# A change to a kernel

A Trainium2 kernel in Tile. Each change is traced through the code before it is run; then its result is given, and at the end why.

## The inputs

From the reference program:

~~~python
D_MODEL = 2048
BATCH = 1
SEQ = 256
DEPTH = 1
GLA_HEADS = 4
GLA_DK = D_MODEL // 16
GLA_DV = D_MODEL // 8
GLA_GATE_RANK = 16
GLA_GATE_TAU = 16.0
GLA_CHUNK = 64
CONV_WIDTH = 4
NSA_HEADS = 8
NSA_KV_HEADS = 2
NSA_GROUP = NSA_HEADS // NSA_KV_HEADS
NSA_HEAD_DIM = 128
CMP_BLOCK = 32
CMP_STRIDE = 16
CMP_HIDDEN = 128
SEL_BLOCK = 64
SEL_TOPK = 16
WINDOW = 512
Q_BLOCK = 128
D_FF = -(-8 * D_MODEL // (3 * 256)) * 256
EPS = 1e-6
NEG = -1e30
GLA_QK = GLA_HEADS * GLA_DK
GLA_VW = GLA_HEADS * GLA_DV
GLA_QKV = 2 * GLA_QK + GLA_VW
NSA_QW = NSA_HEADS * NSA_HEAD_DIM
NSA_KVW = NSA_KV_HEADS * NSA_HEAD_DIM
MIX_WIDTH = GLA_VW + NSA_QW
PROJ_SIZES = (GLA_QKV, GLA_GATE_RANK, GLA_VW, NSA_QW, NSA_KVW, NSA_KVW, NSA_KVW, NSA_KVW, NSA_KVW, NSA_KVW, 3 * NSA_HEADS)
PROJ_WIDTH = sum(PROJ_SIZES)
kernel_name = 'hybrid_gla_nsa_block'
_drawn_inputs = setup_inputs
def setup_inputs(seed: int = 0) -> dict:
    key = jax.random.key(seed)
    ks = jax.random.split(key, 22)
    def dense(k, shape, fan_in):
        return jax.random.normal(k, shape, jnp.float32) * fan_in ** -0.5
    def gain(k, d):
        return 1.0 + 0.02 * jax.random.normal(k, (DEPTH, d), jnp.float32)
    dh = NSA_HEAD_DIM
    return {
        'x': jax.random.normal(ks[0], (BATCH, SEQ, D_MODEL), jnp.float32),
        'attn_norm_g': gain(ks[1], D_MODEL),
        'w_in': dense(ks[2], (DEPTH, D_MODEL, PROJ_WIDTH), D_MODEL),
        'gla_conv_w': dense(ks[3], (DEPTH, CONV_WIDTH, GLA_QKV), CONV_WIDTH),
        'gla_gate_w2': dense(ks[4], (DEPTH, GLA_GATE_RANK, GLA_QK), GLA_GATE_RANK),
        'gla_gate_b': 0.02 * jax.random.normal(ks[5], (DEPTH, GLA_QK), jnp.float32),
        'gla_norm_g': gain(ks[6], GLA_DV),
        'nsa_q_norm_g': gain(ks[7], dh),
        'nsa_kc_norm_g': gain(ks[8], dh),
        'nsa_ks_norm_g': gain(ks[9], dh),
        'nsa_kw_norm_g': gain(ks[10], dh),
        'cmp_k_pos': 0.1 * jax.random.normal(ks[11], (DEPTH, CMP_BLOCK, dh), jnp.float32),
        'cmp_k_w1': dense(ks[12], (DEPTH, CMP_BLOCK * dh, CMP_HIDDEN), CMP_BLOCK * dh),
        'cmp_k_w2': dense(ks[13], (DEPTH, CMP_HIDDEN, dh), CMP_HIDDEN),
        'cmp_v_pos': 0.1 * jax.random.normal(ks[14], (DEPTH, CMP_BLOCK, dh), jnp.float32),
        'cmp_v_w1': dense(ks[15], (DEPTH, CMP_BLOCK * dh, CMP_HIDDEN), CMP_BLOCK * dh),
        'cmp_v_w2': dense(ks[16], (DEPTH, CMP_HIDDEN, dh), CMP_HIDDEN),
        'w_out': dense(ks[17], (DEPTH, MIX_WIDTH, D_MODEL), MIX_WIDTH),
        'ffn_norm_g': gain(ks[18], D_MODEL),
        'w_gate': dense(ks[19], (DEPTH, D_MODEL, D_FF), D_MODEL),
        'w_up': dense(ks[20], (DEPTH, D_MODEL, D_FF), D_MODEL),
        'w_down': dense(ks[21], (DEPTH, D_FF, D_MODEL), D_FF),
    }
def setup_inputs(seed=0):
    import zlib
    import numpy as np
    out = dict(_drawn_inputs(seed))
    spreads = {}
    factors = {'attn_norm_g': 4.508,
     'gla_gate_w2': 4.034,
     'gla_gate_b': 187.674,
     'gla_norm_g': 6.426,
     'nsa_q_norm_g': 8.0,
     'nsa_kc_norm_g': 200.0,
     'nsa_ks_norm_g': 8.0,
     'nsa_kw_norm_g': 8.0,
     'cmp_k_pos': 8.0,
     'ffn_norm_g': 13.061,
     'cmp_v_pos': 8.0}
    for name, (base, spread) in spreads.items():
        noise = np.random.default_rng([zlib.crc32(name.encode()), seed]).standard_normal(out[name].shape)
        drawn = base * np.exp(spread * noise) if base else spread * noise
        out[name] = __import__('jax').numpy.asarray(drawn.astype(out[name].dtype))
    for name, factor in factors.items():
        out[name] = (out[name] * factor).astype(out[name].dtype)
    return out
~~~

## The kernel

This version passes the check below. Parts that the changes do not touch are left out, as marked.

~~~python
from contextlib import ExitStack, nullcontext
import concourse.bass as bass
import concourse.tile as tile
from concourse import mybir
from concourse._compat import with_exitstack
from concourse.masks import make_identity
F32 = mybir.dt.float32
F32R = mybir.dt.float32r
BF16 = mybir.dt.bfloat16
AF = mybir.ActivationFunctionType
ALU = mybir.AluOpType
AX = mybir.AxisListType
P = 128
S = 256
NT = S // P
D = 2048
KT = D // P
DFF = 5632
FB = 512
NFB = DFF // FB
EPS = 1e-6
NEG = -1e30
ISQ = 128.0 ** -0.5
NCMP = 15
TAU = 16.0
WARM = (3, 2, 1)
LINE = 256
LEVELS = (1, 2, 4, 8, 16, 32, 64)
MASKED = LEVELS[1:]
M_UP, M_LOW = len(MASKED), len(MASKED) + 1
C_LR, C_GO, C_NQ, C_KC, C_KS, C_KW, C_NG = 2048, 2064, 3088, 4112, 4624, 5136, 5648
@with_exitstack
def kernel_body(
    ctx: ExitStack, tc: tile.TileContext, x, attn_norm_g, w_in, conv_w, gate_w2, gate_b, gla_norm_g,
    q_g, kc_g, ks_g, kw_g, k_pos, k_w1, k_w2, v_pos, v_w1, v_w2, w_out, ffn_norm_g, w_gate, w_up, w_down,
    out,
):
    nc = tc.nc
    act, mm = nc.scalar.activation, nc.tensor.matmul
    TT, TS, STT = nc.vector.tensor_tensor, nc.vector.tensor_scalar, nc.vector.scalar_tensor_tensor
    kp = ctx.enter_context(tc.tile_pool(name="kp", bufs=1))
    gp = ctx.enter_context(tc.tile_pool(name="gp", bufs=1))
    pp = ctx.enter_context(tc.tile_pool(name="pp", bufs=8, space=bass.MemoryType.PSUM))
    dp = ctx.enter_context(tc.tile_pool(name="dp", bufs=1, space=bass.MemoryType.DRAM))
    cp = tc.alloc_tile_pool(name="cp", bufs=1)
    s1p = tc.alloc_tile_pool(name="s1p", bufs=1)
    s2p = tc.alloc_tile_pool(name="s2p", bufs=1)
    wp = tc.alloc_tile_pool(name="wp", bufs=2)
    n_tiles = [0]
    def slot(pool, tag, bufs, align=None):
        def f(shape, dt=F32):
            n_tiles[0] += 1
            return pool.tile([P] + list(shape), dt, tag=tag, bufs=bufs, name=f"{tag}_{n_tiles[0]}", align_bytes=align)
        return f
    gx = slot(s2p, "gx", 2, LINE)
    g4, g2, g1, small = slot(gp, "g4", 22, LINE), slot(s2p, "g2", 13), slot(s1p, "g1", 7), slot(s1p, "sm", 12)
    def bank():
        n_tiles[0] += 1
        return pp.tile([P, 512], F32, tag="bank", name=f"bank_{n_tiles[0]}")
    def behind(op):
        return tc.issue_after(op.ins) if op is not None else nullcontext()
    def f32(t):
        return t.bitcast(F32)
    urgent, later, background = [], [], []
    asleep = {}
    def side():
        for task in urgent:
            asleep[task] = max(asleep.get(task, 0) - 1, 0)
        for queue in (urgent, later):
            while True:
                task = next((t for t in (urgent if queue is urgent else later[:1]) if not asleep.get(t)), None)
                if task is None:
                    break
                try:
                    asleep[task] = next(task) or 0
                    return
                except StopIteration:
                    queue.remove(task)
    def drain(queue):
        while queue:
            for _ in queue.pop(0):
                pass
    def drive(mains, pace):
        credit = 0.0
        for m in mains:
            for units in m:
                count[0] += units
                if background and 0 < rate[0] <= count[0]:
                    count[0] = 0
                    if next(background[0], None) is None:
                        background.pop(0)
                credit += units
                while credit >= pace:
                    side()
                    credit -= pace
    count, rate = [0], [0]
    last = {}
    def weight(tag, nk, w, bufs, dt=F32R):
        n_tiles[0] += 1
        if tag == "raw":
            t = wp.tile([P, 4 * 536], dt, tag=tag, bufs=bufs, name=f"{tag}_{n_tiles[0]}")
            return t[:, :nk * w].rearrange("p (k w) -> p k w", w=w)
        line = LINE // 4
        t = wp.tile([P, 2, 9 * line], dt, tag=tag, bufs=bufs, name=f"{tag}_{n_tiles[0]}", align_bytes=LINE)
        return t[:, :nk, :w]
    def load(src, nk, w):
        r = weight("raw", nk, w, 3, F32)
        last["dma"] = nc.sync.dma_start(r, src)
        return r
    def split(r, nk, w, k0=0, fine=False):
        res = []
        for k in range(k0, nk, 2):
            h, o = weight("hi", 2, w, 4), weight("lo", 2, w, 4)
            for i, n in ((0, 1), (1, 1)) if fine else ((0, 2),):
                act(h[:, i:i + n], r[:, k + i:k + i + n], AF.Copy)
                last["d"] = TT(o[:, i:i + n], r[:, k + i:k + i + n], f32(h[:, i:i + n]), ALU.subtract)
            res += [(h[:, 0], o[:, 0]), (h[:, 1], o[:, 1])]
        return res
    def fetch(mat, k0, nk, c0, w):
        return load(mat[k0 * P:(k0 + nk) * P, c0:c0 + w].rearrange("(k p) w -> p k w", p=P), nk, w)
    xv = x.rearrange("(t p) d -> p t d", p=P)
    NQ = 4
    def load_x(q):
        xt = g4([NT, 512])
        nc.sync.dma_start(xt, xv[:, :, q * 512:(q + 1) * 512])
        return xt
    def small_loads():
        nc.sync.dma_start(rows[0:16, :], ffn_norm_g.rearrange("o (c p) -> (o c) p", p=P))
        for i, a in enumerate((q_g, kc_g, ks_g, kw_g)):
            nc.sync.dma_start(rows[16 + i:17 + i, :], a)
        nc.sync.dma_start(rows2[0:64, :], conv_w.rearrange("o i (c p) -> (o i c) p", p=P))
        nc.sync.dma_start(rows2[64:96, :], k_pos[0])
        nc.sync.dma_start(rows2[96:128, :], v_pos[0])
        nc.sync.dma_start(w2b[0:16, :], gate_w2[0])
        nc.sync.dma_start(w2b[16:17, :], gate_b)
        nc.sync.dma_start(gng, gla_norm_g.to_broadcast([P, 256]))
        nc.sync.dma_start(cw2[:, 0, :], k_w2[0])
        nc.sync.dma_start(cw2[:, 1, :], v_w2[0])
    wi = w_in[0]
    W0 = 528
    rows0, rows, rows2 = g1([P]), g1([P]), g1([P])
    w2b = cp.tile([P, 512], F32, name="w2b")
    gng = cp.tile([P, 256], F32, name="gng")
    cw2 = cp.tile([P, 2, P], F32, name="cw2")
    x_sb, first = [g4([NT, 512])], [weight("raw", 4, W0, 3, F32)]
    for c in range(2):
        k = slice(2 * c, 2 * c + 2)
        nc.sync.dma_start(x_sb[0][:, :, c * 256:(c + 1) * 256], xv[:, :, c * 256:(c + 1) * 256])
        if c == 0:
            nc.scalar.dma_start(rows0[0:16, :], attn_norm_g.rearrange("o (c p) -> (o c) p", p=P))
            for i in range(2):
                nc.scalar.dma_start(first[0][:, i], wi[i * P:(i + 1) * P, C_LR:C_LR + W0])
        else:
            nc.sync.dma_start(first[0][:, k], wi[2 * P:4 * P, C_LR:C_LR + W0].rearrange("(k p) w -> p k w", p=P))
    x_sb.append(load_x(1))
    first.append(weight("raw", 4, W0, 3, F32))
    for c in range(2):
        last["dma"] = nc.sync.dma_start(
            first[1][:, 2 * c:2 * c + 2], wi[(4 + 2 * c) * P:(6 + 2 * c) * P, C_LR:C_LR + W0].rearrange("(k p) w -> p k w", p=P))
    x_sb += [load_x(2), load_x(3)]
    warm = g1([2, P])
    nc.vector.memset(warm, 0.0)
    act(g1([P]), warm[:, 0, :], AF.Silu)
    wb = bank()
    def warm_up(n):
        for _ in range(n):
            mm(wb[:, :256], warm[:, 0, :], warm, start=True, stop=True)
    warm_up(WARM[0])
    ident = kp.tile([P, P], F32, name="ident")
    make_identity(nc, ident)
    mhalf = kp.tile([P, 16], F32, name="mhalf")
    nc.gpsimd.memset(mhalf, -0.5)
    def transpose(o, i, n=P):
        return nc.tensor.transpose(o, i, ident[:n, :n])
    def rsqrt_(o, i):
        nc.gpsimd.tensor_tensor(o, i, mhalf[:i.shape[0], :i.shape[1]], ALU.pow)
    done = set()
    cols = kp.tile([P, 164], F32, name="cols")
    pc = bank()
    have_rows = transpose(pc[:, 0:16], rows0[:16, :], 16)
    have_cols = nc.vector.tensor_copy(cols[:, 0:16], pc[:, 0:16])
    ag, fg, gains = cols[:, 0:16], cols[:, 16:32], cols[:, 32:36]
    cw = cols[:, 36:100].rearrange("p (i c) -> p i c", i=4)
    pos = cols[:, 100:164].rearrange("p (w j) -> p w j", w=2)
    kgain = cp.tile([P, 3], F32, name="kgain")
    def cols_rest():
        for _ in range(8):
            yield
        nc.gpsimd.memset(w2b, 0.0)
        with behind(last["dma"]):
            small_loads()
        for _ in range(20):
            yield
        pc = bank()
        transpose(pc[:, 0:P], rows2)
        transpose(pc[:, P:P + 20], rows[:20, :], 20)
        nc.vector.tensor_copy(cols[:, 36:164], pc[:, 0:P])
        nc.vector.tensor_copy(cols[:, 16:36], pc[:, P:P + 20])
        TS(kgain, gains[:, 1:4], gains[:, 0:1], None, ALU.mult)
        done.add("cols")
    def flip(src, q, gcol, hi, lo, pairs=range(2), between=None):
        for pair in pairs:
            p = bank()
            for j in range(2):
                k = 2 * pair + j
                for t in range(NT):
                    last["t"] = transpose(p[:, j * S + t * P:j * S + (t + 1) * P], src[:, t, k * P:(k + 1) * P])
                yield
            for group in ((0,), (1,)) if between else ((0, 1),):
                for part in range(2):
                    for j in group:
                        k = 2 * pair + j
                        g, v = gcol[:, 4 * q + k:4 * q + k + 1], p[:, j * S:(j + 1) * S]
                        if part == 0:
                            last["a"] = act(hi[:, k, :], v, AF.Copy, scale=g)
                        else:
                            last["d"] = STT(lo[:, k, :], v, g, f32(hi[:, k, :]), ALU.mult, ALU.subtract)
                if between:
                    between(group[0])
    def squares(src, q, ss):
        for t in range(NT):
            junk = g2([512])
            act(junk, src[:, t, :], AF.Square, accum_out=ss[:, t, q:q + 1])
    def rms(out, ss):
        ms = small([NT])
        nc.vector.tensor_reduce(ms, ss, AX.X, ALU.add)
        TS(ms, ms, 1.0 / D, EPS, ALU.mult, ALU.add)
        rsqrt_(out, ms)
    def chunk(banks, xh, xl, ws, first_, end, parts=((0, 512),), t_first=False, onto=False):
        order = [(k, t) for k in range(4) for t in range(NT)]
        if t_first:
            order.sort(key=lambda kt: kt[1])
        for k, t in order:
            wh, wl = ws[k]
            for i, (a, m) in enumerate(((xh, wh), (xh, wl), (xl, wh))):
                for (off, w), bk in zip(parts, banks):
                    last["mm"] = mm(
                        bk[t], a[:, k, t * P:(t + 1) * P], m[:, off:off + w],
                        start=(first_ and k == 0 and i == 0), stop=(end and k == 3 and i == 2), skip_group_check=onto)
                yield 2
    n_h, n_l = [], []
    first_rest = iter(())
    def proj(c0, evac, parts=((0, 512),), start=None):
        w = parts[-1][0] + parts[-1][1]
        banks = [[bank()[:, :pw] for _ in range(NT)] for _, pw in parts]
        ws = start(0) if start else None
        for q in range(NQ):
            if not start:
                ws = split(fetch(wi, 4 * q, 4, c0, w), 4, w)
            for i, u in enumerate(chunk(banks, n_h[q], n_l[q], ws, q == 0, q == 3, parts)):
                yield u
                if start and q == 0 and i == 5:
                    with behind(last["mm"]):
                        next(first_rest)
                if start and i == (12 if q == 0 else 6) and q < 3:
                    with behind(last["mm"] if q == 0 else None):
                        nxt = start(q + 1)
            if start and q < 3:
                ws = nxt
        evac(banks)
    ssx = cp.tile([P, NT, NQ], F32, name="ssx")
    rx = cp.tile([P, NT], F32, name="rx")
    rx2 = cp.tile([P, NT], F32, name="rx2")
# ... lines 264 to 266 left out
        def one(i):
            with behind(have_cols), behind(last["a"]), behind(last["d"]):
                last["a"] = act(h[:, i], r[:, i], AF.Copy)
                last["d"] = TT(o[:, i], r[:, i], f32(h[:, i]), ALU.subtract)
            res.append((h[:, i], o[:, i]))
# ... lines 272 to 276 left out
        for _ in turn:
# ... lines 278 to 281 left out
        for _ in flip(x_sb[0], 0, ag, hi, lo, (1,)):
# ... lines 283 to 286 left out
    def first_chunk(q):
        nonlocal first_rest
        hi, lo = g4([4, S], F32R), g4([4, S], F32R)
        n_h.append(hi)
        n_l.append(lo)
# ... lines 292 to 298 left out
        for _ in range(3):
# ... lines 300 to 302 left out
        for _ in turn:
# ... lines 304 to 312 left out
    lrT = cp.tile([P, S], F32, name="lrT")
    nc.gpsimd.memset(lrT, 1.0)
    gout = [g4([NT, 512]) for _ in range(2)]
    def ev_go(b):
        def f(banks):
            if b == 0:
                lr = small([NT, 16])
                for t in range(NT):
                    TS(lr[:, t, :], banks[0][t][:, 0:16], rx[:, t:t + 1], None, ALU.mult)
            for t in range(NT):
                at = 0
                for bk in banks:
                    src = bk[t][:, 16:] if b == 0 and at == 0 else bk[t]
                    n = src.shape[1]
                    act(gout[b][:, t, at:at + n], src, AF.Silu, scale=rx[:, t:t + 1])
                    at += n
            if b == 0:
                later.append(gla_gate(lr))
        return f
    lmask = cp.tile([P, len(MASKED) + 2, P], F32, name="lmask")
    cneg = cp.tile([P, 2, P], BF16, name="cneg")
    identb = cp.tile([P, P], BF16, name="identb")
    mneg = cp.tile([P, NT, NCMP], F32, name="mneg")
    mone = cp.tile([P, NT, NCMP], F32, name="mone")
    def affine(ap, pattern, base, cm, fill=0.0):
        nc.gpsimd.affine_select(
            out=ap, in_=ap, pattern=pattern, compare_op=ALU.is_ge, fill=fill, base=base, channel_multiplier=cm)
    def constants():
        nc.gpsimd.memset(lmask, 1.0)
        affine(lmask[:, M_UP, :], [[1, P]], -1, -1)
        affine(lmask[:, M_LOW, :], [[-1, P]], -1, 1)
        for li, l in enumerate(MASKED):
            nb = P // (2 * l)
            v = lmask[:, li, :].rearrange("p (b h i) -> p b h i", h=2, i=l)
            for half, row0 in ((1, 0), (0, l)):
                affine(v[:, :, half, :], [[-2 * l, nb], [0, l]], -row0, 1)
                affine(v[:, :, half, :], [[2 * l, nb], [0, l]], row0 + l - 1, -1)
        cnegf = g1([2, P])
        nc.gpsimd.memset(cnegf, 0.0)
        affine(cnegf, [[0, 2], [-1, P]], 0, 1, NEG)
        nc.vector.tensor_copy(cneg, cnegf)
        nc.vector.tensor_copy(identb, ident)
        nc.gpsimd.memset(mneg, 0.0)
        affine(mneg, [[P, NT], [-16, NCMP]], -31, 1, NEG)
        nc.gpsimd.memset(mone, 1.0)
        affine(mone, [[P, NT], [-16, NCMP]], -31, 1, 0.0)
    dec = {}
    def gla_gate(lr):
        dec["f"], dec["r"] = g4([4, S]), g4([4, S])
        nc.gpsimd.memset(dec["r"], 0.0)
        for _ in range(20):
            yield
# ... lines 365 to 370 left out
        for _ in range(24):
# ... lines 372 to 384 left out
        for _ in range(4):
# ... lines 386 to 390 left out
        yield
    kk, qq = (g4([2, 2, 2, P]) for _ in range(2))
    v_sb = [g4([1024]) for _ in range(NT)]
    def turn_pair(src, pair):
        p = bank()
        for j in range(2):
            for t in range(NT):
                c = (2 * pair + j) * P
                transpose(p[:, j * S + t * P:j * S + (t + 1) * P], src[:, t, c:c + P])
            yield
        return p.rearrange("p (j s) -> p j s", j=2)
    def scaled(banks):
        u = g4([NT, 512])
        for t in range(NT):
            act(u[:, t, :], banks[0][t], AF.Copy, scale=rx[:, t:t + 1])
        return u
    def conv(u, ct, dst):
        assert "cols" in done
        yield 24
        for pair in range(2):
            ps = yield from turn_pair(u, pair)
            y = g2([2, S])
            for c in range(2):
                ch = ct + 2 * pair + c
                act(y[:, c, :], ps[:, c, :], AF.Copy, scale=cw[:, 3, ch:ch + 1])
                for i in range(1, 4):
                    STT(y[:, c, i:], ps[:, c, :S - i], cw[:, 3 - i, ch:ch + 1], y[:, c, i:], ALU.mult, ALU.add)
            yield from dst(pair, y)
    def ev_conv(ct, dst):
        def f(banks):
            urgent.append(conv(scaled(banks), ct, dst))
        return f
    def to_qk(near, far):
        def f(pair, y):
            act(near[:, pair, 0 if near is kk else 1], y[:, :, 0:P], AF.Silu)
            act(far[:, pair, 0 if far is qq else 1], y[:, :, S - 1:P - 1:-1], AF.Silu)
            done.add((near is kk, pair))
            yield
        return f
    def to_v(b):
        def f(pair, y):
            v = g2([2, S])
            act(v[:, :, 0:P], y[:, :, 0:P], AF.Silu)
            act(v[:, :, P:], y[:, :, S - 1:P - 1:-1], AF.Silu)
            done.add(("v", 2 * b + pair))
            urgent.append(turn_v(2 * b + pair, v))
            yield
        return f
    def turn_v(pair, v):
        yield 26
        p = bank()
        for t in range(NT):
            for c in range(2):
                transpose(p[:, t * S + c * P:t * S + (c + 1) * P], v[:, c, t * P:(t + 1) * P])
            yield
        for t in range(NT):
            nc.scalar.copy(v_sb[t][:, pair * 2 * P:(pair + 1) * 2 * P], p[:, t * S:(t + 1) * S])
        v_ready.add(pair)
# ... lines 449 to 451 left out
    def gla_decay(hp, gap):
        e = dec[hp] = {}
        def cut(a, l):
            return a.rearrange("p b h (n r i) -> p (b h n) r i", r=2, i=l)
        def blocks(a):
            return a.rearrange("p (b n) i -> p b n i", b=2)
        f_, r_ = (dec[name].rearrange("p c s -> p (c s)").rearrange("p (g b h s) -> p g b h s", g=2, b=2, h=2)[:, hp] for name in "fr")
        k_, q_ = kk[:, hp], qq[:, hp]
        for l in LEVELS:
            e[l] = g2([2, 2, P])
            f, r, q, k, ev = (cut(a, l) for a in (f_, r_, q_, k_, e[l]))
            n = f.shape[1]
# ... lines 464 to 477 left out
            for _ in range(gap):
                yield
        off, first_g = g2([2, 2, P]), small([2, 1])
        e["off"] = off
        TS(first_g, f_[:, 0, :, 0:1], 1.0 / TAU, None, ALU.mult)
# ... lines 483 to 487 left out
    def gla_scores(h, res):
        e, hh, hp = dec[h // 2], h % 2, h // 2
        near, far = kk[:, hp, :, hh], qq[:, hp, :, hh]
        (sc0, sc1), (sc, sof) = ((t[:, 0], t[:, 1]) for t in (g1([2, P]), g1([2, P])))
        todo = [(near[:, 0], far[:, 1]), (far[:, 0], near[:, 1])]
        todo += [(e[l][:, 0, hh], e[l][:, 1, hh]) for l in LEVELS] + [(e["off"][:, 0, hh], e["off"][:, 1, hh])]
        def pick(to, m, src):
            nc.vector.copy_predicated(to, lmask[:, m, :].bitcast(mybir.dt.uint32), src)
        for at in range(0, len(todo), 4):
# ... lines 497 to 515 left out
    def gla_out(h, res):
# ... lines 517 to 524 left out
        yield
        ss = small([NT])
        for t in range(NT):
            junk = g1([256])
            act(junk, po[:, t * 256:(t + 1) * 256], AF.Square, scale=ISQ, accum_out=ss[:, t:t + 1])
        ro = small([NT])
        TS(ro, ss, 1.0 / 256, EPS, ALU.mult, ALU.add)
        rsqrt_(ro, ro)
        TS(ro, ro, ISQ, None, ALU.mult)
        y = g2([NT, 256])
        gv = slice((h % 2) * 256, (h % 2 + 1) * 256)
        for t in range(NT):
# ... lines 537 to 539 left out
    def gla_turn(h, y):
        yield 26
        if h % 2 == 0:
            m_h[h // 2], m_l[h // 2] = g4([4, S], F32R), g4([4, S], F32R)
        p = bank()
        for j in range(2):
            for t in range(NT):
                transpose(p[:, j * S + t * P:j * S + (t + 1) * P], y[:, t, j * P:(j + 1) * P])
            yield
        put_mix(h // 2, slice(2 * (h % 2), 2 * (h % 2) + 2), slice(0, S), p.rearrange("p (j s) -> p j s", j=2))
        done.add(("out", h))
    def in_parts(hi, lo, ps):
        act(hi, ps, AF.Copy)
        last["d"] = TT(lo, ps, f32(hi), ALU.subtract)
    def put_mix(i, js, ts, ps):
        in_parts(m_h[i][:, js, ts], m_l[i][:, js, ts], ps)
    def gla_mix():
        res = [{} for _ in range(4)]
        while not all((i, pair) in done for i in (False, True) for pair in range(2)) or not all(("v", i) in done for i in range(4)):
            yield
        yield from gla_decay(0, GAP0)
        for _ in range(6):
# ... lines 562 to 582 left out
    def ev_kc(banks):
        urgent.append(turn_kc(scaled(banks)))
    def turn_kc(u):
        yield 20
        st["uT"] = g4([2, 2, S])
        for pair in range(2):
            ps = yield from turn_pair(u, pair)
            nc.scalar.copy(st["uT"][:, pair], ps)
        later.insert(1 if later else 0, compress())
    def ev_kv(br):
        def f(banks):
            if br == 0:
                for name, shape in (("kh", [2, 2, S]), ("kl", [2, 2, S]), ("vh", [2, NT, S]), ("vl", [2, NT, S])):
                    st[name] = g4(shape, F32R)
            if br == 1:
                gate = st["gate"] = cp.tile([P, NT, 24], F32, name="gate")
            for t in range(NT):
# ... lines 600 to 604 left out
                if br == 1:
                    gt = small([24])
                    TS(gt, banks[1][t][:, S:], rx[:, t:t + 1], -1.0, ALU.mult, ALU.mult)
                    TS(gt, gt, 80.0, None, ALU.min)
# ... lines 609 to 612 left out
    def key_norm(br, t, ps):
        ss = small([2])
        for h in range(2):
            junk = g1([P])
            act(junk, ps[:, h * P:(h + 1) * P], AF.Square, accum_out=ss[:, h:h + 1])
        rk = small([2])
        TS(rk, ss, rx2[:, t:t + 1], 1.0 / 128, ALU.mult, ALU.mult)
        TS(rk, rk, EPS, None, ALU.add)
        rsqrt_(rk, rk)
        TS(rk, rk, rx[:, t:t + 1], None, ALU.mult)
        kk = g1([2, P])
        for h in range(2):
            TS(kk[:, h, :], ps[:, h * P:(h + 1) * P], rk[:, h:h + 1], None, ALU.mult)
        urgent.append(key_turn(br, t, kk))
    def key_turn(br, t, kk):
        yield 24
        p = bank()
        for h in range(2):
            transpose(p[:, h * P:(h + 1) * P], kk[:, h, :])
        yield
        g, pv = kgain[:, 1 + br:2 + br], p[:, :S].rearrange("p (h s) -> p h s", h=2)
        kh, kl = (st[name][:, br, :, t * P:(t + 1) * P] for name in ("kh", "kl"))
        act(kh, pv, AF.Copy, scale=g)
        STT(kl, pv, g, f32(kh), ALU.mult, ALU.subtract)
        done.add(("key", br, t))
    kcm = cp.tile([P, 2 * NCMP], F32, name="kcm")
    vcm = cp.tile([P, 2, P], F32R, name="vcm")
    N2 = 2 * NCMP
    G3, N3 = 32, 2 * 32 + NCMP
    def thrice(a):
        return a.unsqueeze(2).to_broadcast([P, a.shape[1], 3, NCMP])
    def groups(a):
        return a[:, :, :3 * G3].rearrange("p h (g n) -> p h g n", n=G3)[:, :, :, :NCMP]
    def compress():
        uT = st["uT"]
        def rows_of(i):
            res = []
            for j in range(2):
                to, j0 = g4([8, P]), (i % 2 * 2 + j) * 1024
                nc.gpsimd.dma_start(to, (k_w1, v_w1)[i // 2][0, j0:j0 + 1024, :].rearrange("(j p) h -> p j h", p=P))
                res.append(to)
            return res
        nxt = [rows_of(0), rows_of(1)]
        for w in range(2):
            ph = bank()
            nc.vector.memset(ph[:, :P], 0.0)
            for half in range(2):
                j0 = 16 * half
                r = nxt.pop(0)
                blk = g2([16, 2, NCMP])
                for h in range(2):
                    u = uT[:, w, h, j0:j0 + 240].rearrange("p (n j) -> p j n", j=16)
# ... lines 665 to 673 left out
                if w == 0:
                    nxt.append(rows_of(2 + half))
            hs = g1([P])
            nc.vector.tensor_copy(hs, ph[:, :P])
            for _ in range(10):
                yield
            pt = bank()
            transpose(pt[:, :P], hs)
            hid = g1([32])
            nc.vector.tensor_reduce(hid, pt[:, :P].rearrange("p (g m) -> p m g", g=4), AX.X, ALU.add)
            if w == 0:
                act(hid, hid, AF.Silu)
            else:
                hid3 = g2([2, P])
                nc.gpsimd.memset(hid3, 0.0)
                act(groups(hid3), thrice(hid[:, :N2].rearrange("p (h n) -> p h n", h=2)), AF.Silu)
            for _ in range(14):
                yield
            pk = bank()
            if w == 0:
                mm(pk[:N2, :P], hid[:, :N2], cw2[:, 0, :], start=True, stop=True)
                ss = small([1])
                junk = g1([P])
                act(junk[:N2], pk[:N2, :P], AF.Square, accum_out=ss[:N2])
                TS(ss[:N2], ss[:N2], 1.0 / 128, EPS, ALU.mult, ALU.add)
                rk = small([1])
                rsqrt_(rk[:N2], ss[:N2])
                kk = g1([P])
                TS(kk[:N2], pk[:N2, :P], rk[:N2], None, ALU.mult)
                for _ in range(25):
# ... lines 704 to 716 left out
    def ev_nq(kv):
        def f(banks):
            ss = small([NT, 4])
            q = g4([NT, 512])
            for t in range(NT):
                for j in range(4):
                    junk = g1([P])
                    act(junk, banks[0][t][:, j * P:(j + 1) * P], AF.Square, accum_out=ss[:, t, j:j + 1])
                nc.vector.tensor_copy(q[:, t, :], banks[0][t])
            s_ = sc[kv] = cp.tile([P, NT, 4], F32, name=f"sc{kv}")
# ... lines 727 to 734 left out
    def turn_q(kv, q):
        yield 26
        qf, qh, ql = g4([4, S]), g4([4, S], F32R), g4([4, S], F32R)
        for pair in range(2):
            js = slice(2 * pair, 2 * pair + 2)
            ps = yield from turn_pair(q, pair)
            in_parts(qh[:, js], ql[:, js], ps)
            nc.scalar.copy(qf[:, js], ps)
        nq[kv] = qf, qh, ql
    def nsa_scores(kv, t, res):
# ... lines 745 to 748 left out
        gv = st["gate"][:, t, 12 * kv:12 * kv + 12].rearrange("p (h b) -> p b h", b=3)
        pr = [g4([2, 2, ns]) for _ in range(2)] if t else [g4([4, 2, ns])]
        pr = [pr[j // 2][:, j % 2] if t else pr[0][:, j] for j in range(4)]
        mxs, nb, sums = small([4, 2]), small([4, 2]), small([4, 2])
        pc_ = bank()
        for j in range(4):
# ... lines 755 to 765 left out
            for b in range(2):
                act(pr[j][:, b, :], sv[:, b, :], AF.Exp, bias=nb[:, j, b:b + 1], scale=scv[:, j:j + 1],
                    accum_out=sums[:, j, b:b + 1])
        c = small([4, NCMP])
        TT(c, pc_[:, :4 * NCMP].rearrange("p (h n) -> p h n", h=4), scv.unsqueeze(2).to_broadcast([P, 4, NCMP]), ALU.mult)
        TT(c, c, mneg[:, t, :].unsqueeze(1).to_broadcast([P, 4, NCMP]), ALU.add)
        mx = small([4])
        nc.vector.tensor_reduce(mx, c, AX.X, ALU.max)
        TT(c, c, mx.unsqueeze(2).to_broadcast([P, 4, NCMP]), ALU.subtract)
        act(c, c, AF.Exp)
        sm = small([4])
        nc.vector.tensor_reduce(sm, c, AX.X, ALU.add)
        nc.vector.reciprocal(sm, sm)
        TT(sm, sm, gv[:, 0, :], ALU.mult)
        TT(c, c, mone[:, t, :].unsqueeze(1).to_broadcast([P, 4, NCMP]), ALU.mult)
        c3 = g2([4, P])
        nc.gpsimd.memset(c3, 0.0)
        TT(groups(c3), thrice(c), sm.unsqueeze(2).unsqueeze(3).to_broadcast([P, 4, 3, NCMP]), ALU.mult)
        rs = small([4, 2])
        nc.vector.reciprocal(rs, sums)
        TT(rs, rs, gv[:, 1:3, :].rearrange("p b h -> p h b"), ALU.mult)
# ... lines 787 to 790 left out
    def nsa_out(kv, t, res):
        pr, c, tb = res["pr"], res["c"], slice(t * P, (t + 1) * P)
        if t == 0:
            m_h[2 + kv], m_l[2 + kv] = g4([4, S], F32R), g4([4, S], F32R)
        todo = [None] + [(b, s_) for b in range(2) for s_ in range(t + 1)]
        pts = []
        def turn(i):
            pt = bank()
            n = P if i else N3
            parts = [g2([512], F32R) for _ in range(2 if i else 1)]
            for j in range(4):
                src = pr[j][:, todo[i][0], todo[i][1] * P:(todo[i][1] + 1) * P] if i else c[:, j, :N3]
# ... lines 803 to 815 left out
        for _ in range(2):
            yield
        for i, at in enumerate(todo):
# ... lines 819 to 830 left out
        tiles = [(kv, t) for kv in range(2) for t in range(NT)]
        res = {u: {} for u in tiles}
        def ready(u):
            while u[0] not in nq or not all(("key", br, t) in done for br in range(2) for t in range(NT)):
                yield
# ... lines 836 to 840 left out
        for _ in range(2):
# ... lines 842 to 845 left out
    ssh = kp.tile([P, NT, NQ], F32, name="ssh")
    hscale, hback = kp.tile([P, NT], F32, name="hscale"), kp.tile([P, NT], F32, name="hback")
    def w_out_half(half):
        assert all(("out", h) in done for h in range(4))
        for n in range(4):
            banks = [bank() for _ in range(NT)]
            for c in range(2):
                i = 2 * half + c
                ws = split(fetch(w_out[0], 4 * i, 4, n * 512, 512), 4, 512)
                if c == half == 0:
                    h_sb.append(load_x(n))
                yield from chunk([banks], m_h[i], m_l[i], ws, c == 0, c == 1)
            for t in range(NT):
                TT(h_sb[n][:, t, :], banks[t], h_sb[n][:, t, :], ALU.add)
            if half:
                hi, lo = g4([4, S], F32R), g4([4, S], F32R)
                hT_h.append(hi)
                hT_l.append(lo)
                urgent.append(turn_h(n, hi, lo))
# ... lines 865 to 868 left out
    OLD = (1, 3)
# ... lines 870 to 873 left out
    def pair_forms(pair, v):
        f = g2([4, P])
        a0, a1, b0, b1 = v[:, 0, :P], v[:, 0, P:], v[:, 1, :P], v[:, 1, P:]
        TT(f[:, 0], b1, a1, ALU.subtract)
        TT(f[:, 1], f[:, 0], b0, ALU.subtract)
        TT(f[:, 2], b0, b1, ALU.subtract)
        TT(f[:, 3], a0, f[:, 1], ALU.add)
        r = forms[pair] = g4([2, 4, P], F32R)
        in_parts(r[:, 0], r[:, 1], f)
    def late_forms():
        for pair in PAIRS7:
            if pair not in EARLY7:
                for _ in range(6):
                    yield
                v, ks = g2([2, S]), slice(2 * pair % 4, 2 * pair % 4 + 2)
                with behind(last["d"]):
                    TT(v, f32(hT_h[pair // 2][:, ks]), f32(hT_l[pair // 2][:, ks]), ALU.add)
                    pair_forms(pair, v)
    def turn_h(n, hi, lo):
        for _ in range(4 if n < 3 else 0):
            yield
        squares(h_sb[n], n, ssh)
        if n == 0:
            TS(hback, ssh[:, :, 0], 1.0 / 512, EPS, ALU.mult, ALU.add)
            rsqrt_(hscale, hback)
            TT(hback, hback, hscale, ALU.mult)
        hs = g4([NT, 512])
        for t in range(NT):
            act(hs[:, t, :], h_sb[n][:, t, :], AF.Copy, scale=hscale[:, t:t + 1])
        for pair in range(2):
            p = bank()
            for j in range(2):
# ... lines 906 to 908 left out
                yield
            v = g2([2, S])
            for j in range(2):
                k = 2 * pair + j
# ... lines 913 to 919 left out
    SUMS = {f: (2, 5, 7) if f >= ALL7 else (7,) for f in range(2, NFB)}
# ... lines 921 to 923 left out
    def sum_rows(f, pair):
        n_tiles[0] += 1
        gate, up = gx([2, 512]), gx([2, 512])
        for to, m in ((gate, w_gate), (up, w_up)):
            with behind(last["dma"]):
                nc.sync.dma_start(to, m[0][2 * pair * P:(2 * pair + 2) * P, f * FB:(f + 1) * FB].rearrange("(k p) w -> p k w", p=P))
        for _ in range(3):
            yield True
        for o, i in ((up[:, 0], up[:, 1]), (up[:, 1], gate[:, 1]), (gate[:, 1], up[:, 0]), (gate[:, 0], gate[:, 1])):
            with behind(last["d"]):
                TT(o, o, i, ALU.add)
            yield True
        to = row_sums[f, pair] = [dp.tile([P, 2, 512], F32, name=f"sums{i}_{f}_{pair}") for i in range(2)]
        for part, a in zip(to, (up, gate)):
            nc.gpsimd.dma_start(part, a)
        for _ in range(1):
            yield True
    rf = kp.tile([P, NT], F32, name="rf")
    fw = {}
    def ffn_pools():
        nonlocal g2, small
        for pool in (wp, s2p, s1p, cp):
            pool.release()
        fr = ctx.enter_context(tc.tile_pool(name="fr", bufs=1, reuse_waits="tile"))
        fs = ctx.enter_context(tc.tile_pool(name="fs", bufs=1, reuse_waits="tile"))
        fp = ctx.enter_context(tc.tile_pool(name="fp", bufs=1, reuse_waits="tile"))
        fw["sum"] = slot(fs, "fsum", 2, LINE)
        fw["raw"], fw["two"] = slot(fr, "fraw", 3, LINE), slot(fp, "ftwo", 4, LINE)
        g2, small = slot(fs, "f2", 6), slot(fs, "fm", 4)
    def load4(parts):
        r, at = fw["raw"]([4, 512]) if fw else weight("raw", 4, 512, 3, F32), 0
        for mat, k0, nk, c0 in parts:
            nc.sync.dma_start(r[:, at:at + nk], mat[k0 * P:(k0 + nk) * P, c0:c0 + 512].rearrange("(k p) w -> p k w", p=P))
            at += nk
        return r
    def two_parts():
        w = fw["two"]([2, 4, 512], F32R)
        return w[:, 0], w[:, 1]
    def parts_of(src):
        if not fw:
            return split(src, 4, 512)
        n = src.shape[1]
        hi, lo = two_parts()
        in_parts(hi[:, :n], lo[:, :n], src)
        return [(hi[:, k], lo[:, k]) for k in range(n)]
    def sums_of(r):
        s = fw["sum"]([4, 512])
        TT(s[:, 0:2], r[:, 1:3], r[:, 3:4].to_broadcast([P, 2, 512]), ALU.add)
        TT(s[:, 2], s[:, 1], r[:, 1], ALU.add)
        TT(s[:, 3], s[:, 2], r[:, 0], ALU.add)
        return s
    fetched = {}
    def fetch_sums(fb, pair):
        if (fb, pair) in row_sums:
            to = fetched[fb, pair] = fw["sum"]([4, 512])
            for i, part in enumerate(row_sums[fb, pair]):
                nc.gpsimd.dma_start(to[:, 2 * i:2 * i + 2], part)
    banks = {}
    def gate_up(fb):
        def product(q, a, w, k):
            if q not in banks:
                banks[q] = bank()
            for x, m in ((a[0], w[k][0]), (a[0], w[k][1]), (a[1], w[k][0])):
                mm(banks[q], x, m, start=todo[q] == total[q], stop=todo[q] == 1)
                todo[q] -= 1
        def tokens(k, t):
            assert k in turned
            return tuple(x[k // 4][:, k % 4, t * P:(t + 1) * P] for x in (hT_h, hT_l))
        order, sevens = (ORDER0, ORDER1, ORDER)[0 if fb == 0 else 1 if fb < ALL7 else 2], FIRST7.get(fb, PAIRS7)
        last7 = max(sevens, key=order.index)
        todo = dict.fromkeys((1, 5, 6, 7), 3 * len(sevens))
        todo.update(dict.fromkeys((2, 3, 4), 3 * len(sevens) + 6 * (8 - len(sevens))))
        todo[8] = 6 * (8 - len(sevens))
        total = dict(todo)
        if fb > 1:
            urgent.append(turn_act(fb - 1, (8, 8)))
        for at, pair in enumerate(order):
            if fb > 1 and pair not in sevens:
                drain(urgent)
            if fb == 0 and at == len(OLD):
                ffn_pools()
            a, b = 2 * pair, 2 * pair + 1
            ready = row_sums.get((fb, pair))
            if at < 7:
                fetch_sums(fb, order[at + 1])
            r = load4([(w_gate[0], a, 2, fb * FB), (w_up[0], a, 1 if ready else 2, fb * FB)])
            if ready:
                s4 = fetched.pop((fb, pair))
            if pair in sevens:
                w = parts_of(r[:, 0:3])
                if not ready:
                    s4 = sums_of(r)
                f = [tuple(forms[pair][:, i, j] for i in range(2)) for j in range(4)]
                raw = {1: (tokens(b, 0), 1), 2: (tokens(a, 0), 0), 3: (f[3], 2)}
                of_sums = {5: (f[0], 0), 7: (f[2], 1), 6: (f[1], 2), 4: (tokens(a, 1), 3)}
                for q in (6, 1, 5, 7, 2, 3, 4) if at == 7 else (1, 2, 3, 5, 7, 6, 4):
                    if q in of_sums and len(of_sums) == 4:
                        ws = parts_of(s4)
                        if ready:
                            ws = [ws[k] for k in (1, 0, 3, 2)]
                    if q in raw:
                        x, k = raw[q]
                        product(q, x, w, k)
                    else:
                        x, k = of_sums.pop(q)
                        product(q, x, ws, k)
                    yield 2
            else:
                w = parts_of(r)
                for q, t, m in ((2, 0, 0), (3, 0, 1), (4, 1, 0), (8, 1, 1)):
                    for j in range(2):
                        product(q, tokens(a + j, t), w, 2 * m + j)
                        yield 2
            if pair == last7:
                q1, u, q5u, q7u, q57u = (g2([512]) for _ in range(5))
                act(q1, banks[1], AF.Copy)
                TT(u, banks[6], q1, ALU.add)
                TT(q5u, banks[5], u, ALU.subtract)
                TT(q7u, banks[7], u, ALU.add)
                TT(q57u, banks[5], q7u, ALU.subtract)
                if fb == 1:
                    urgent.append(turn_act(0, (1, 5)))
                if fb:
                    seed(0, DOWN[min(fb - 1, 1)])
        if fb == 0:
            drain(urgent)
            rms(rf, ssh)
            TT(rf, rf, hback, ALU.mult)
        gs = hidden[fb] = []
        for t, (g, gq, u_, uq) in enumerate(((q1, 2, q5u, 3), (q7u, 4, q57u, 8))):
            TT(g, banks[gq], g, ALU.add)
            act(g, g, AF.Silu, scale=rf[:, t:t + 1])
            if total[uq]:
                TT(u_, banks[uq], u_, ALU.add)
            STT(g, u_, rf[:, t:t + 1], g, ALU.mult, ALU.mult)
            gs.append(g)
    hidden, acts = {}, {}
    def turn_act(fb, qs):
        for _ in range(2):
            yield
        gs = hidden.pop(fb)
        hi, lo = acts[fb] = g4([4, S], F32R), g4([4, S], F32R)
        for t in range(NT):
            ts = slice(t * P, (t + 1) * P)
            p = banks[qs[t]]
            for j in range(4):
                transpose(p[:, j * P:(j + 1) * P], gs[t][:, j * P:(j + 1) * P])
                if j % 2:
                    yield
            pv = p.rearrange("p (j s) -> p j s", j=4)
            in_parts(hi[:, :, ts], lo[:, :, ts], pv)
        if fb == NFB - 1:
            for pair in range(2):
                yield
                yield
                v, ks = g2([2, S]), slice(2 * pair, 2 * pair + 2)
                TT(v, f32(hi[:, ks]), f32(lo[:, ks]), ALU.add)
                pair_forms(8 + pair, v)
    DOWN = ((6, 7), (2, 3), (6, 7), (4, 8)), ((1, 6), (7, 5), (2, 3), (4, 1))
    def seed(n, qs):
        for t in range(NT):
            nc.scalar.copy(banks[qs[n][t]], h_sb[n][:, t, :])
    def down(f):
        ah, al = acts.pop(f)
        qs = DOWN[min(f, 1)]
        for n in range(4):
            bs = [banks[q] for q in qs[n]]
            ws = parts_of(load4([(w_down[0], 4 * f, 4, n * 512)]))
            if n < 3 and (f or n != 1):
                seed(n + 1, qs)
            yield from chunk([bs], ah, al, ws, False, True, onto=True)
            for t in range(NT):
                nc.scalar.copy(h_sb[n][:, t, :], bs[t])
            if n == 0 and not f:
                seed(2, qs)
    def down_last():
        f = NFB - 1
        ah, al = acts.pop(f)
        at = {q: banks[b] for q, b in ((5, 8), (7, 6), (6, 2), (2, 3), (3, 1), (1, 7), (4, 5))}
        def tokens(k, t):
            return tuple(x[:, k, t * P:(t + 1) * P] for x in (ah, al))
        def products(bk, x, w, first=False, end=False, onto=True):
            for i, (u, m) in enumerate(((x[0], w[0]), (x[0], w[1]), (x[1], w[0]))):
                mm(bk, u, m, start=(first and i == 0), stop=(end and i == 2), skip_group_check=onto)
        def plain(ws, bk, t):
            for k in range(4):
                products(bk, tokens(k, t), ws[k], end=k == 3)
                yield 2
        def put(n, t, bk):
            for c in range(0, 512, 256):
                o, v = h_sb[n][:, t, c:c + 256], bk[:, c:c + 256]
                (nc.vector.tensor_copy if c and n else nc.scalar.copy)(o, v)
                (nc.sync if c else nc.scalar).dma_start(out[t * P:(t + 1) * P, n * 512 + c:n * 512 + c + 256], o)
        def put_sum(n, t, x, y):
            o = h_sb[n][:, t, :]
            TT(o, x, y, ALU.add)
            nc.sync.dma_start(out[t * P:(t + 1) * P, n * 512:(n + 1) * 512], o)
        ws = parts_of(load4([(w_down[0], 4 * f, 4, 0)]))
        nc.scalar.copy(at[2], h_sb[1][:, 0, :])
        nc.scalar.copy(at[3], h_sb[2][:, 0, :])
        nc.scalar.copy(banks[4], h_sb[3][:, 0, :])
        for t, b in enumerate((7, 5)):
            yield from plain(ws, banks[b], t)
            put(0, t, banks[b])
        nc.scalar.copy(at[4], h_sb[1][:, 1, :])
        for pair in range(2):
            a, b = 2 * pair, 2 * pair + 1
            r = load4([(w_down[0], 4 * f + a, 2, 512), (w_down[0], 4 * f + a, 2, 1024)])
            w = parts_of(r[:, 0:3])
            ws = parts_of(sums_of(r))
            fo = [tuple(forms[8 + pair][:, i, j] for i in range(2)) for j in range(4)]
            of = {1: (tokens(b, 0), w[1]), 2: (tokens(a, 0), w[0]), 3: (fo[3], w[2]), 5: (fo[0], ws[0]),
                  7: (fo[2], ws[1]), 6: (fo[1], ws[2]), 4: (tokens(a, 1), ws[3])}
            for q in (6, 1, 5, 7, 2, 3, 4) if pair else (2, 3, 5, 7, 6, 1, 4):
                onto = q in (2, 3, 4)
                products(at[q], *of[q], not pair and not onto, bool(pair), onto)
                yield 2
        ws = parts_of(load4([(w_down[0], 4 * f, 4, 1536)]))
        q1, u, q5u, q7u, q57u = (g2([512]) for _ in range(5))
        act(q1, at[1], AF.Copy)
        nc.scalar.copy(at[1], h_sb[3][:, 1, :])
        TT(u, at[6], q1, ALU.add)
        TT(q5u, at[5], u, ALU.subtract)
        TT(q7u, at[7], u, ALU.add)
        TT(q57u, at[5], q7u, ALU.subtract)
        put_sum(1, 0, at[2], q1)
        put_sum(2, 0, at[3], q5u)
        put_sum(1, 1, at[4], q7u)
        put_sum(2, 1, h_sb[2][:, 1, :], q57u)
        for t, bk in enumerate((banks[4], at[1])):
            yield from plain(ws, bk, t)
            put(3, t, bk)
    drive([proj(C_LR, ev_go(0), ((0, 256), (256, 272)), first_chunk)], 2)
    constants()
    background += [sum_rows(f, pair) for f in sorted(SUMS) for pair in SUMS[f]]
    rate[0] = 12
    drive([proj(C_GO + 512, ev_go(1)), proj(0, ev_conv(0, to_qk(qq, kk))), proj(512, ev_conv(4, to_qk(kk, qq))),
           proj(1024, ev_conv(8, to_v(0))), proj(1536, ev_conv(12, to_v(1)))], 1.5)
    later.append(gla_mix())
    rate[0] = 26
    drive([proj(C_KC, ev_kc), proj(C_KS, ev_kv(0)),
           proj(C_KW, ev_kv(1), ((0, 256), (256, 280))), proj(C_NQ, ev_nq(0))], 2.5)
    later.append(nsa_mix())
    rate[0] = 18
    drive([proj(C_NQ + 512, ev_nq(1))], 2.5)
    rate[0] = 14
    drive([w_out_half(0)], 2.4)
    drain(urgent)
    drain(later)
    rate[0] = 14
    drive([w_out_half(1)], 6)
    for f in range(NFB):
        if f == 1:
            later.append(late_forms())
        drive([gate_up(f)], 2 if f == 0 else 3)
        if f:
            drain(urgent)
            if f == NFB - 1:
                urgent.append(turn_act(f, (8, 8)))
            drive([down(f - 1)], 3)
    drain(urgent)
    for t, b in enumerate((7, 5)):
        nc.scalar.copy(banks[b], h_sb[0][:, t, :])
    drive([down_last()], 3)
_INS = ['x', 'attn_norm_g', 'w_in', 'gla_conv_w', 'gla_gate_w2', 'gla_gate_b', 'gla_norm_g', 'nsa_q_norm_g',
        'nsa_kc_norm_g', 'nsa_ks_norm_g', 'nsa_kw_norm_g', 'cmp_k_pos', 'cmp_k_w1', 'cmp_k_w2', 'cmp_v_pos',
        'cmp_v_w1', 'cmp_v_w2', 'w_out', 'ffn_norm_g', 'w_gate', 'w_up', 'w_down']
def kernel(**inputs):
    import numpy as _np
    import concourse.bacc as _bacc
    import concourse.tile as _tile
    from concourse import mybir as _mybir
    from concourse.bass_utils import run_bass_kernel_spmd as _run
    nc = _bacc.Bacc("TRN2", target_bir_lowering=False, num_devices=1)
    arrays, args = {}, []
    for name in _INS:
        a = _np.ascontiguousarray(inputs[name])
        if name == 'x':
            a = a.reshape(S, D)
        arrays[f"in_{name}_dram"] = a
        args.append(nc.dram_tensor(f"in_{name}_dram", a.shape, _mybir.dt.from_np(a.dtype), kind="ExternalInput").ap())
    args.append(nc.dram_tensor("out_0_dram", (S, D), _mybir.dt.float32, kind="ExternalOutput").ap())
    with _tile.TileContext(nc) as tc:
        kernel_body(tc, *args)
    r = _run(nc, [arrays], core_ids=[0])
    return r.results[0]["out_0_dram"].reshape(1, S, D)
~~~

## The check

Each version is built for the chip and then run in the instruction-level simulator with its race detector on. The run must end, and the outputs must be finite and agree with the reference within bounds. A version can fail by a data race, a semaphore race, a deadlock, NaN or inf, wrong values, a read of memory that it has not written, or a refusal by the build. The simulator fills memory that was never written with NaN and refuses most reads of bytes that still belong to an earlier tile. Tile gives a tile its slot at its first write; tiles of one tag take their slots in the order in which the code first writes them, while other ready work may be reordered; a deadlock over slots is found when the kernel is built.

## Change 1, to the kernel above

~~~diff
--- before.py
+++ after.py
@@ -53,7 +53,7 @@
             return pool.tile([P] + list(shape), dt, tag=tag, bufs=bufs, name=f"{tag}_{n_tiles[0]}", align_bytes=align)
         return f
     gx = slot(s2p, "gx", 2, LINE)
-    g4, g2, g1, small = slot(gp, "g4", 22, LINE), slot(s2p, "g2", 13), slot(s1p, "g1", 7), slot(s1p, "sm", 12)
+    g4, g2, g1, small = slot(gp, "g4", 21, LINE), slot(s2p, "g2", 13), slot(s1p, "g1", 7), slot(s1p, "sm", 12)
     def bank():
         n_tiles[0] += 1
         return pp.tile([P, 512], F32, tag="bank", name=f"bank_{n_tiles[0]}")
~~~

### Trace

1. The diff has one hunk. In `g4, g2, g1, small = slot(gp, "g4", 22, LINE), ...` the bufs count of tag "g4" in pool `gp` drops from 22 to 21. No shape, index, semaphore, PSUM bank or other tag is touched. A g4 tile is `[4, S]` or equal in size: 1024 words, 4096 bytes per partition, so 4 KiB is freed.

2. Could the build refuse it for space? SBUF use only shrinks. `align_bytes=LINE` is 256 and 4096 is a multiple of it, so alignment does not change. Refusal for space is closed.

3. Could the smaller ring give a race or a stale read? Every g4 tile is taken through `pool.tile(...)`, and Tile orders a slot's new owner after all accessors of the old one. Fewer slots mean longer waits, not missing ones. What remains is whether more than 21 g4 tiles must be alive at the same moment.

4. Early phase, for scale. `x_sb` holds 4, `n_h` and `n_l` hold 8, `gout` 2, `kk, qq` 2, `v_sb` 2, `dec["f"], dec["r"]` 2. The x tiles die after the flips, and more come from `scaled`, `turn_kc`, `ev_kv` and `rows_of`. Many of these are short-lived and end by work that needs no later g4 tile, and parts of `ev_kv`, `gla_out` and `nsa_mix` are left out. No finding is drawn from this phase.

5. FFN phase, long-lived tiles. `h_sb.append(load_x(n))` for n = 0..3 gives 4, which live until `put` and `put_sum` in `down_last`. `hi, lo = g4([4, S], F32R), g4([4, S], F32R)` in `w_out_half(1)`, appended to `hT_h` and `hT_l`, gives 8. They are read by `tokens(k, t)` in each `gate_up`, even for a pair in `sevens`: `raw = {1: (tokens(b, 0), 1), 2: (tokens(a, 0), 0), ...}`. So 12 live through `gate_up(10)`.

6. Next, `r = forms[pair] = g4([2, 4, P], F32R)`: one tile per pair in `PAIRS7`, last read in `gate_up(10)`. How many pairs? The definition is in lines 865 to 868, left out. Printed lines bear on it: `todo[8] = 6 * (8 - len(sevens))` together with `if total[uq]:`, where `uq` is 3 or 8. `total[3]` is never zero, so the guard has use only where `len(sevens)` is 8. `ALL7` as the boundary for `ORDER`, and `late_forms` filling pairs outside `EARLY7`, fit that reading: from `ALL7` on, all eight pairs are sevens. That gives 8 forms, 20 tiles in all.

7. Then `hi, lo = acts[fb] = g4([4, S], F32R), g4([4, S], F32R)` in `turn_act`. For fb > 1 it is queued at the head of `gate_up(fb)` for fb - 1 and finished by `drain(urgent)` before `down(fb - 1)`. The earlier acts were popped and read by `down(fb - 2)`, which precedes. The sum is 4 + 8 + 8 + 2 = 22, exactly the old count. With 21, `hi` takes the last slot and `lo` has none.

8. Can a slot come free without `lo`? The holders are `h_sb` (needed to the end), `hT_*` and `forms` (last read in `gate_up(10)`), and `hi` itself (read by `down`). Take a middle trip, fb = 5: `lo` of acts[4] waits. `down(4)` needs it: `yield from chunk([bs], ah, al, ws, ...)` multiplies `al` into the banks of `qs[0]`, which are 1 and 6. `gate_up(6)` writes `banks[1]` and `banks[6]` with start, and must follow `nc.scalar.copy(h_sb[n][:, t, :], bs[t])` on the same banks. So the next reads of `hT_*` and `forms` stand behind `down(4)`, which stands behind `lo`, which stands behind their release. Reordering of ready work cannot help, since the chain is one of data and banks.

9. Could the last trip escape? At fb = 10 the forms and hT end inside the same `gate_up`, so acts[9] could be served, and `pair_forms(8 + pair, v)` comes after those releases. The middle trips come before that and already block.

10. Forecast: space shrinks safely and ordering stays tracked, but the FFN loop needs 22 g4 tiles at once and has 21. The build should find the cycle over slots. The remaining doubt is the unseen length of `PAIRS7`; the `total[uq]` guard supports eight.

Verdict before the run: it deadlocks (chance of passing: 7 in 100).

### Result

The version deadlocked.

~~~text
DeadlockException: Deadlock detected!
Tile g4_873_4887 (needed by I-4902, InstTensorTensor from kernel.py::553) is waiting for a slot of tag 'g4' of pool 'gp' (bufs=21); all of that tag's slots are held by g4_537_3041, g4_592_3303, g4_634_3516, g4_676_3718, g4_709_3919, g4_710_3920, g4_724_3979, g4_733_4013, g4_734_4039, g4_735_4040, g4_749_4096, g4_758_4130, g4_759_4156, g4_760_4157, g4_774_4213, g4_783_4247, g4_784_4273, g4_785_4274, g4_844_4669, g4_850_4715, g4_872_4886.
Tile ftwo_883_5050 (needed by I-5051, InstActivation from kernel.py::552) is waiting for a slot of tag 'ftwo' of pool 'fp' (bufs=4); all of that tag's slots are held by ftwo_875_4919, ftwo_877_4954, ftwo_879_4985, ftwo_881_5018.
Tile fraw_896_5163 (needed by I-5164, InstDMACopy from kernel.py::956) is waiting for a slot of tag 'fraw' of pool 'fr' (bufs=3); all of that tag's slots are held by fraw_882_5047, fraw_888_5087, fraw_892_5129.
Tile fsum_894_5135 (needed by I-5136, InstTensorTensor from kernel.py::971) is waiting for a slot of tag 'fsum' of pool 'fs' (bufs=2); all of that tag's slots are held by fsum_884_5053, fsum_890_5093.
If the tiles on a line above must be live at the same time, raise bufs= for their tag or give some of them another tag.
  line 1206, in kernel: with _tile.TileContext(nc) as tc:
~~~

## Trying a fix

Steps 7 and 8 found this. With bufs=21, `g4_872` is the act `hi` and `g4_873` the waiting `lo`, written by the subtraction of `in_parts`. The other 20 holders match 4 + 8 + 8. The `ftwo`, `fraw` and `fsum` lines are queues behind it.

~~~diff
--- before.py
+++ after.py
@@ -950,4 +950,5 @@
         fw["sum"] = slot(fs, "fsum", 2, LINE)
         fw["raw"], fw["two"] = slot(fr, "fraw", 3, LINE), slot(fp, "ftwo", 4, LINE)
+        fw["low"] = slot(fp, "flow", 1, LINE)
         g2, small = slot(fs, "f2", 6), slot(fs, "fm", 4)
     def load4(parts):
@@ -1063,5 +1064,5 @@
             yield
         gs = hidden.pop(fb)
-        hi, lo = acts[fb] = g4([4, S], F32R), g4([4, S], F32R)
+        hi, lo = acts[fb] = g4([4, S], F32R), (g4 if fb == NFB - 1 else fw["low"])([4, S], F32R)
         for t in range(NT):
             ts = slice(t * P, (t + 1) * P)
~~~

The loop then needs 21 `g4` tiles plus one `flow` slot, whose last reader, `down(fb - 2)`, precedes `gate_up(fb)`. The final `lo` stays in `g4`, where forms and `hT` tiles come free, so it need not await `down(9)`. Tag `g4` keeps its 21 slots and the earlier phase its 4 KiB. The FFN phase returns to the passing version's total, so the main risk is how the pools are laid out. Chance of passing: 89 in 100.

The patched version passed the check.

The pass confirms that 21 `g4` slots serve every phase once one `lo` has a slot elsewhere. The patch cures the fault. It gives back the change's 4 KiB in the FFN phase, where `flow` takes it, and keeps the saving before `ffn_pools`. The `fb == NFB - 1` branch was not tested apart from the new slot. The printed code shows no other place to mend, and the patched version was not run on a chip.

## Why change 1 failed

A tile waits for a free slot of its tag, as the message says, and a slot comes free only after the last use of its tile. Before the change the count of 22 matched the need of the FFN loop exactly, so `lo` had a slot while `h_sb`, `hT_h`, `hT_l`, `forms` and `hi` were live. No spare slot covered a lower count.

On a chip. The build stops while the instructions are being ordered, so no program exists and nothing reaches a chip.

The trace in hindsight. The forecast was right. Step 7 decided it, with `hi` served and `lo` left waiting. Step 8 worked `acts[4]` as its example; the tile numbers place the block likely already at `acts[0]`, before `down(0)`, and the same chain holds there. Step 6 rested on left-out lines when it inferred eight pairs in `PAIRS7` from `total[uq]`; the holder list bears that out, with eight tiles left over for `forms`. Step 4 left the early phase open; the stop falls in the FFN phase, and the patched version passes with 21 slots in `g4`.

To carry over. When a change lowers a tag's bufs, count the tiles of that tag that can be live at once: in a loop, those that live across it plus those that a trip itself takes. Where the count exceeds bufs, a tile has to wait, and it waits forever only if the last use of every holder stands behind it or behind another tile that waits forever; one holder that comes free without either is enough.
